# Transformer stack of feed-forward, gated MLP, latent attention and mixed-attention blocks

A Trainium2 kernel in Tile, and a series of changes to it. Each change is traced through the code, then its result is given.

Two generators, one per tile of 128 tokens, walk through the same layers, and each `yield` takes one weight chunk. The driver fetches each chunk into a ring, splits it into a high and a low part, hands it to stream 0, and hands it to stream 1 six steps later. Every product with a weight chunk is three matmuls into PSUM, while the vector, scalar and GPSIMD engines do normalisation, activations, softmax and the splits. Work queued with `later` is traced a counted number of chunks after it is queued, so the order in which code is traced fixes which value each read sees. Tile slots are taken at first write and come free when the traced reads and writes are done, and semaphores are generated from those dependencies.

## The inputs

The reference program's inputs, by name, type and shape:

~~~text
x: float32 [1, 256, 1024]
positions: int32 [1, 256]
ffn_pre_g: float32 [2, 2, 1024]
ffn_post_g: float32 [2, 2, 1024]
ffn_w_gate: float32 [2, 2, 1024, 2816]
ffn_w_up: float32 [2, 2, 1024, 2816]
ffn_w_down: float32 [2, 2, 2816, 1024]
mix_pre_g: float32 [2, 1024]
mix_post_g: float32 [2, 1024]
gmlp_w_in: float32 [1, 1024, 4096]
gmlp_ln_g: float32 [1, 2048]
gmlp_ln_b: float32 [1, 2048]
gmlp_w_s: float32 [1, 16, 128, 128]
gmlp_b_s: float32 [1, 16, 128]
gmlp_w_out: float32 [1, 2048, 1024]
kv_norm_g: float32 [1024]
w_dkv: float32 [1024, 320]
kv_a_norm_g: float32 [256]
w_ukv: float32 [256, 2048]
mla_w_dq: float32 [1, 1024, 512]
mla_q_norm_g: float32 [1, 512]
mla_w_uq: float32 [1, 512, 1536]
mla_w_o: float32 [1, 1024, 1024]
g_mix_2: float32 [1, 1024]
w_in_2: float32 [1, 1024, 5128]
b_forget_2: float32 [1, 8]
g_ret_norm_2: float32 [1, 512]
w_ret_o_2: float32 [1, 512, 1024]
g_fox_q_2: float32 [1, 64]
g_fox_k_2: float32 [1, 64]
w_fox_o_2: float32 [1, 512, 1024]
w_out_2: float32 [1, 1024, 1024]
g_ffn_2: float32 [1, 1024]
w_gate_2: float32 [1, 1024, 2816]
w_up_2: float32 [1, 1024, 2816]
w_down_2: float32 [1, 2816, 1024]
~~~

## The kernel

This version passes the check below. Parts that the changes do not touch are left out, as marked.

~~~python
from contextlib import ExitStack
import numpy as np
import concourse.bass as bass
import concourse.tile as tile
from concourse import mybir
from concourse._compat import with_exitstack
F32 = mybir.dt.float32
F32R = mybir.dt.float32r
I32 = mybir.dt.int32
AF = mybir.ActivationFunctionType
ALU = mybir.AluOpType
AX = mybir.AxisListType
P = 128
D = 1024
KD = D // P
FF = 2816
NG = FF // 256
HALF = 2048
NH = 8
E = 1024
LAG = 6
AHEAD = 5
RING = 10
RAW = 3
URGENT = 400
RMS_EPS = 1e-6
LN_EPS = 1e-5
NEG = -1e30
GC = {}
_o = 0
for _n, _k in (
    ("ffn0", 8), ("ffn1", 8), ("ffn2", 8), ("ffn3", 8), ("mix0", 8), ("mix1", 8),
    ("kv", 8), ("kva", 2), ("qn", 4), ("mix2", 8), ("ffn4", 8), ("ret", 4), ("foxq", 1), ("foxk", 1),
):
    GC[_n] = _o
    _o += _k
NGC = _o
TWO_PI = 2.0 * np.pi
GRID = 4096.0
MAGIC = 12582912.0
CC = {}
# ... lines 42 to 47 left out
NCC = _o
DC = {}
# ... lines 50 to 56 left out
NDC = _o
# ... lines 58 to 82 left out
def angle_parts():
    out = []
    for e in (24, 16, 8):
        m = float(np.fmod(2.0 ** e, TWO_PI))
        if m > np.pi:
            m -= TWO_PI
        hi = float(np.round(m * GRID) / GRID)
        out.append((e, hi, m - hi))
    c1 = float(np.round(TWO_PI * GRID) / GRID)
    return out, c1, TWO_PI - c1
@with_exitstack
def body(ctx: ExitStack, tc: tile.TileContext, a: dict, out: bass.AP, stop=None, dbg=None):
    nc = tc.nc
    V, S, G, PE = nc.vector, nc.scalar, nc.gpsimd, nc.tensor
    base = ctx.enter_context(tc.tile_pool(name="base", bufs=1))
    ring = ctx.enter_context(tc.tile_pool(name="ring", bufs=1))
    psg = ctx.enter_context(tc.tile_pool(name="psg", bufs=2, space=bass.MemoryType.PSUM))
    psa = ctx.enter_context(tc.tile_pool(name="psa", bufs=1, space=bass.MemoryType.PSUM))
    pst = ctx.enter_context(tc.tile_pool(name="pst", bufs=2, space=bass.MemoryType.PSUM))
    def f32(x):
        return x.bitcast(F32)
    cst = base.tile([P, NCC], F32, name="cst")
    nc.sync.dma_start(cst[:, :P], a["c1"][:, :P])
    gain = base.tile([P, NGC], F32, name="gain")
    ident = cst[:, slice(*CC["ident"])]
    mask = cst[:, slice(*CC["mask"])]
    tri = cst[:, slice(*CC["tri"])]
    hp = base.tile([P, 1], F32, name="hp")
    hn = base.tile([P, 8], F32, name="hn")
    V.memset(hp, 0.5)
    V.memset(hn, -0.5)
    def small(n=1, tag=None, bufs=8):
        return base.tile([P, n], F32, name="sm", tag=tag or f"sm{n}", bufs=bufs)
    def pow_(o, i, up=False):
        n = o.shape[-1]
        G.tensor_tensor(o, i, hp if up else hn[:, :n], op=ALU.pow)
    chunks = []
    for ph in a["phases"]:
        chunks += ph
    loaded = {}
    def fetch(i):
        if i >= len(chunks) or i in loaded:
            return
        src, n = chunks[i]
        raw = ring.tile([P, E], F32, name="raw", bufs=RAW)
        nc.sync.dma_start(raw[:, :n], src)
        hi = ring.tile([P, E], F32R, name="hi", bufs=RING)
        lo = ring.tile([P, E], F32R, name="lo", bufs=RING)
        split(hi[:, :n], lo[:, :n], raw[:, :n])
        loaded[i] = (hi, lo)
    def mm3(o, l, r, start, stop_):
        PE.matmul(o, l[0], r[0], start=start, stop=False)
        PE.matmul(o, l[0], r[1], start=False, stop=False)
        PE.matmul(o, l[1], r[0], start=False, stop=stop_)
    def sl(pair, *idx):
        return tuple(x[idx] for x in pair)
    def urgent():
        return tc.high_priority(offset=URGENT)
    def view(pair, n, k):
        return tuple(x[:, :n].rearrange("p (k c) -> p k c", k=k) for x in pair)
    def rows(key, n, tag, bufs, pool=base, scale=None):
        if key not in shared:
            r = pool.tile([P, n], F32, name=tag, tag=tag, bufs=bufs)
            nc.sync.dma_start(r, a[key[0]][key[1]:key[1] + 1, key[2]:key[2] + n].to_broadcast([P, n]))
            if scale is not None:
                G.tensor_scalar(r, r, scale, None, op0=ALU.mult)
            shared[key] = r
        return shared[key]
    shared = {}
    class St:
        pass
    def later(st, n, fn, *args):
        st.later.append([n + 1, fn, args])
    def touch(x):
        G.tensor_copy(x[:, 0:1], sts[-1].mark)
        return x
    def load_x(t):
        st = St()
        st.t, st.rot, st.later = t, 2, []
        st.h = base.tile([P, D], F32, name=f"h{t}")
        for q in range(2):
            c = slice(512 * q, 512 * q + 512)
            nc.sync.dma_start(st.h[:, c], a["x"][t * P:(t + 1) * P, c])
        return st
    def transposes(st, src, ngroup):
        tr = pst.tile([P, 4, P], F32, name="tr")
        for k in range(4):
            PE.transpose(tr[:, k, :], src[:, (4 * ngroup + k) * P:(4 * ngroup + k + 1) * P], ident)
        return tr
    def xt_tiles(st):
        hi = base.tile([P, KD, P], F32R, name=f"xth{st.t}")
        lo = base.tile([P, KD, P], F32R, name=f"xtl{st.t}")
        return hi, lo
    def gained(hi, lo, tr, k0, g0, n=4):
        y = base.tile([P, 4, P], F32, name="y", tag="pt", bufs=2)[:, :n]
        g = gain[:, g0:g0 + n].unsqueeze(2).to_broadcast([P, n, P])
        V.tensor_tensor(y, tr[:, :n, :], g, op=ALU.mult)
        split(hi[:, k0:k0 + n, :], lo[:, k0:k0 + n, :], y)
    def make_xt(st, src, g0, tiles=None):
        hi, lo = tiles or xt_tiles(st)
        for q in range(2):
            tr = transposes(st, src, q)
            gained(hi, lo, tr, 4 * q, g0 + 4 * q)
        return hi, lo
    def junk():
        return base.tile([P, D], mybir.dt.bfloat16, name="junk", tag="junk", bufs=1)
    def norm_stats(st, src, v):
        x2 = small()
        S.activation(junk(), src, AF.Square, accum_out=x2)
        t = st.t
        st.w, st.c, st.ch, st.cc = (base.tile([P, 1], F32, name=n, tag=f"{n}{t}", bufs=2) for n in ("w", "c", "ch", "cc"))
        V.tensor_scalar(st.w, x2, 1.0 / D, RMS_EPS, op0=ALU.mult, op1=ALU.add)
        st.w1 = st.w
        if v is not None:
            st.w1 = small(tag=f"w1{t}", bufs=2)
            V.tensor_copy(st.w1, st.w)
            V.tensor_tensor(st.w, st.w, v, op=ALU.mult)
        pow_(st.c, st.w)
        V.tensor_scalar(st.ch, st.c, 0.5, None, op0=ALU.mult)
        V.tensor_tensor(st.cc, st.c, st.c, op=ALU.mult)
    def prepare(name, row, beta, nxt):
        pg = base.tile([P, D], F32, name="pg")
        gn = base.tile([P, D], F32, name="gn")
        nc.sync.dma_start(touch(pg), a[name][row:row + 1, :].to_broadcast([P, D]))
        nc.sync.dma_start(touch(gn), a["pre"][nxt:nxt + 1, :].to_broadcast([P, D]))
        for st in sts:
            st.x = base.tile([P, D], F32, name=f"x{st.t}")
        for k in range(0, D, 256):
            c = slice(k, k + 256)
            for st in sts:
                G.tensor_tensor(st.x[:, c], st.h[:, c], gn[:, c], op=ALU.mult)
            G.tensor_scalar(pg[:, c], pg[:, c], 32.0 * beta, None, op0=ALU.mult)
            G.tensor_tensor(gn[:, c], gn[:, c], pg[:, c], op=ALU.mult)
        shared["pg"] = pg, gn
    def post(st, eps):
        pg, pgg = shared["pg"]
        x, acc = st.x, st.acc
        halves = [(q, slice(512 * q, 512 * q + 512)) for q in range(2)]
        ss = small(2)
        jk = junk()
        hi, lo = xt_tiles(st)
        tmp = [base.tile([P, 512], F32, name="pt", tag="pt", bufs=2) for q in range(2)]
        with urgent():
            for q, c in halves:
                S.activation(jk[:, c], acc[q], AF.Square, accum_out=ss[:, q:q + 1])
                V.tensor_tensor(tmp[q], acc[q], pgg[:, c], op=ALU.mult)
            v = small()
            V.tensor_scalar(v, ss[:, 0:1], ss[:, 1:2], eps, op0=ALU.add, op1=ALU.add)
            s = small()
            pow_(s, v, up=True)
            trs = []
            for q, c in halves:
                V.scalar_tensor_tensor(x[:, c], x[:, c], s, tmp[q], op0=ALU.mult, op1=ALU.add)
                tr = transposes(st, x, q)
                S.copy(hi[:, 4 * q:4 * q + 4, :], tr)
                V.tensor_tensor(lo[:, 4 * q:4 * q + 4, :], tr, f32(hi[:, 4 * q:4 * q + 4, :]), op=ALU.subtract)
            r = small()
            V.reciprocal(r, s)
            for q, c in halves:
                V.scalar_tensor_tensor(tmp[q], acc[q], r, pg[:, c], op0=ALU.mult, op1=ALU.mult)
                G.tensor_tensor(st.h[:, c], st.h[:, c], tmp[q], op=ALU.add)
            norm_stats(st, st.h, v)
        st.xt = hi, lo
    def plain(st, x, g0):
        st.xt = make_xt(st, x, g0)
        norm_stats(st, x, None)
    def acc_tile(st):
        return [psa.tile([P, 512], F32, name=f"a{st.t}{q}") for q in range(2)]
    def g_tile():
        return psg.tile([P, 512], F32, name="g")
    def own(st, q):
        return psa.tile([P, 512], F32, name=f"a{st.t}{q}")
    def rot(st):
        st.rot = (st.rot + 1) % 3
        return g_tile() if st.rot == 2 else own(st, st.rot)
    def split(hi, lo, src):
        S.copy(hi, src)
        V.tensor_tensor(lo, src, f32(hi), op=ALU.subtract)
    def rows_gemm(acc, lhs, w, k, first, last):
        for q in range(2):
            mm3(acc[q], sl(lhs, slice(None), k), sl(w, slice(None), slice(512 * q, 512 * q + 512)), first, last)
    def unit(st, ps, lhs=None, nq=4, nk=2, n=512):
        for q in range(nq):
            w = yield
            k_gemm(ps, lhs or st.xt, w, nk * q, q == 0, q == nq - 1, nk, n)
    def k_gemm(o, lhs, w, k0, first, last, nk, n):
        w = view(w, nk * n, nk)
        for k in range(nk):
            mm3(o, sl(lhs, slice(None), k0 + k), sl(w, slice(None), k), first and k == 0, last and k == nk - 1)
    def ffn(st, inner={}):
        fts = {}
        def up(j):
            ps = g_tile()
            yield from unit(st, ps)
            th = base.tile([P, 256], F32, name="th", tag="th", bufs=2)
            S.activation(th, ps[:, :256], AF.Tanh, scale=st.ch)
            V.scalar_tensor_tensor(th, th, 1.0, ps[:, :256], op0=ALU.add, op1=ALU.mult)
            f = base.tile([P, 256], F32, name="f", tag="f", bufs=2)
            V.scalar_tensor_tensor(f, th, st.cc, ps[:, 256:], op0=ALU.mult, op1=ALU.mult)
            fts[j] = f
            st.mark = f[:, 0:1]
            later(st, 2, turn, j)
        def turn(j):
            f = fts[j]
            tr = pst.tile([P, 4, P], F32, name="tr")
            for k in range(2):
                PE.transpose(tr[:, k, :], f[:, k * P:(k + 1) * P], ident)
            hi = base.tile([P, 2, P], F32R, name="fth", tag="fth", bufs=3)
            lo = base.tile([P, 2, P], F32R, name="ftl", tag="ftl", bufs=3)
            split(hi, lo, tr[:, :2, :])
            fts[j] = hi, lo
        def down(j):
            if j == 0:
                st.acc = acc_tile(st)
            for k in range(2):
                w = yield
                f = fts[j]
                rows_gemm(st.acc, f, w, k, j + k == 0, j == NG - 1 and k == 1)
        for j in range(NG):
            yield from up(j)
            if j:
                yield from down(j - 1)
            if callable(inner.get(j)):
                inner[j]()
            elif j in inner:
                yield from inner[j]
        yield from down(NG - 1)
    def gmlp(st, pool):
        t = st.t
        def gelu(o, ps):
            S.activation(o, ps, AF.Square, scale=st.c)
            G.tensor_scalar(o, o, 0.044715, 1.0, op0=ALU.mult, op1=ALU.add)
            V.scalar_tensor_tensor(o, ps, st.c, o, op0=ALU.mult, op1=ALU.mult)
            S.activation(o, o, AF.Tanh, scale=float(np.sqrt(2.0 / np.pi)))
            V.scalar_tensor_tensor(o, o, 1.0, ps, op0=ALU.add, op1=ALU.mult)
        wst, bst, lg, lb = shared["ws"]
        st.w4 = small(tag="w4", bufs=2)
        V.tensor_scalar(st.w4, st.w, 4.0 * D * RMS_EPS, None, op0=ALU.mult)
        z = pool.tile([P, HALF], F32, name=f"z{t}")
        stats = pool.tile([P, 4, 6], F32, name=f"bn{t}")
        for j in range(4):
            ps = own(st, j % 2)
# ... lines 325 to 327 left out
            V.bn_stats(stats[:, j, :], z[:, c])
        mv = small(2)
        V.bn_aggr(mv, stats)
        ve = small()
        V.scalar_tensor_tensor(ve, st.w, 4.0 * LN_EPS, mv[:, 1:2], op0=ALU.mult, op1=ALU.add)
        r = small()
        pow_(r, ve)
        mr = small()
        V.scalar_tensor_tensor(mr, mv[:, 0:1], -1.0, r, op0=ALU.mult, op1=ALU.mult)
        for j in range(4):
            c = slice(512 * j, 512 * j + 512)
            S.activation(z[:, c], z[:, c], AF.Identity, bias=mr, scale=r)
            G.tensor_tensor(z[:, c], z[:, c], lg[:, c], op=ALU.mult)
            V.tensor_tensor(z[:, c], z[:, c], lb[:, c], op=ALU.add)
        gts = {}
        if t:
            prepare("mix_post_g", 0, 1.0, 1)
        def gate(j):
            ps = g_tile()
            yield from unit(st, ps)
            u = pool.tile([P, 512], F32, name="u", tag="u", bufs=2)
            gelu(u, ps)
            gts[j] = u
            later(st, 3 if j == 0 else 2, spatial, j)
            later(st, 4, turn, j)
        def spatial(j):
            u = gts[j]
            sv = pst.tile([P, 4, P], F32, name="tr")
            for k in range(4):
                gi = 4 * j + k
                PE.matmul(sv[:, k, :], wst[:, gi, :], z[:, gi * P:(gi + 1) * P], start=True, stop=True)
            for k in range(4):
                gi = 4 * j + k
                V.scalar_tensor_tensor(u[:, k * P:(k + 1) * P], sv[:, k, :], bst[:, gi:gi + 1],
                                       u[:, k * P:(k + 1) * P], op0=ALU.add, op1=ALU.mult)
        def turn(j):
            tr = transposes(st, gts[j], 0)
            hi = pool.tile([P, 4, P], F32R, name="gth", tag="gth", bufs=2)
            lo = pool.tile([P, 4, P], F32R, name="gtl", tag="gtl", bufs=2)
            split(hi, lo, tr)
            gts[j] = hi, lo
        def down(j):
            if j == 0:
                st.acc = acc_tile(st)
            for k in range(4):
                w = yield
                rows_gemm(st.acc, gts[j], w, k, j + k == 0, j == 3 and k == 3)
# ... lines 375 to 379 left out
    def gmlp_consts(pool):
        wst = pool.tile([P, 16, P], F32, name="wst")
        nc.sync.dma_start(touch(wst.rearrange("p g t -> p (g t)")), a["ws"])
        bst = pool.tile([P, 16], F32, name="bst")
        nc.sync.dma_start(bst, a["bs"])
        lg, lb = (pool.tile([P, HALF], F32, name=n) for n in ("lng", "lnb"))
        nc.sync.dma_start(touch(lg), a["gmlp_ln_g"].to_broadcast([P, HALF]))
        nc.sync.dma_start(touch(lb), a["gmlp_ln_b"].to_broadcast([P, HALF]))
        for j in range(4):
            G.tensor_tensor(wst[:, 4 * j:4 * j + 4, :], wst[:, 4 * j:4 * j + 4, :],
                            tri.unsqueeze(1).to_broadcast([P, 4, P]), op=ALU.mult)
        shared["ws"] = wst, bst, lg, lb
    def rope_tables():
        parts, c1, c2 = angle_parts()
        pi = base.tile([P, 2], I32, name="posi")
        nc.sync.dma_start(pi, a["positions"])
        pf = base.tile([P, 2], F32, name="posf")
        V.tensor_copy(pf, pi)
        tm = base.tile([P, 512], F32, name="rp", tag="pt", bufs=2)
        ra, rh, rl, rt, rd = (tm[:, 64 * k:64 * k + 64] for k in range(5))
        invf = cst[:, slice(*CC["invf"])]
        for t in range(2):
            V.tensor_scalar(ra[:, 32 * t:32 * t + 32], invf, pf[:, t:t + 1], None, op0=ALU.mult)
        def rnd(o, i, unit):
            V.tensor_scalar(o, i, MAGIC * unit, None, op0=ALU.add)
            V.tensor_scalar(o, o, -MAGIC * unit, None, op0=ALU.add)
        first = True
        for e, hi, lo in parts:
            rnd(rt, ra, 2.0 ** e)
            V.tensor_tensor(ra, ra, rt, op=ALU.subtract)
            if first:
                V.tensor_scalar(rh, rt, hi * 2.0 ** -e, None, op0=ALU.mult)
                V.tensor_scalar(rl, rt, lo * 2.0 ** -e, None, op0=ALU.mult)
            else:
                V.scalar_tensor_tensor(rh, rt, hi * 2.0 ** -e, rh, op0=ALU.mult, op1=ALU.add)
                V.scalar_tensor_tensor(rl, rt, lo * 2.0 ** -e, rl, op0=ALU.mult, op1=ALU.add)
# ... lines 416 to 428 left out
        tab = base.tile([P, 2, 2, 2, 32], F32, name="tab")
# ... lines 430 to 438 left out
        shared["tab"] = tab
    def rope(o, x, tmp, cos2, sin2, n):
        def b(z):
            return z.unsqueeze(1).to_broadcast([P, n, z.shape[-1]])
        V.tensor_tensor(tmp[:, :, 0:32], x[:, :, 32:64], b(sin2[:, 0:32]), op=ALU.mult)
        V.tensor_tensor(tmp[:, :, 32:64], x[:, :, 0:32], b(sin2[:, 32:64]), op=ALU.mult)
        V.tensor_tensor(x, x, b(cos2), op=ALU.mult)
        V.tensor_tensor(o, x, tmp, op=ALU.add)
    def softmax(st, pool, ps, nh, nk, scale):
        p = pool.tile([P, nh, nk], F32, name="p", tag="p", bufs=3)
        m = mask[:, 256 - nk:].unsqueeze(1).to_broadcast([P, nh, nk])
        V.scalar_tensor_tensor(p, ps.rearrange("p (h k) -> p h k", h=nh), scale, m, op0=ALU.mult, op1=ALU.add)
        mx = small(nh)
        V.tensor_reduce(out=mx, in_=p, axis=AX.X, op=ALU.max)
        V.tensor_scalar(mx, mx, -1.0, None, op0=ALU.mult)
        sm = small(nh)
        for h in range(nh):
            S.activation(p[:, h, :], p[:, h, :], AF.Exp, bias=mx[:, h:h + 1], accum_out=sm[:, h:h + 1])
        rs = small(nh)
        V.reciprocal(rs, sm)
        V.tensor_tensor(p, p, rs.unsqueeze(2).to_broadcast([P, nh, nk]), op=ALU.mult)
        return p.rearrange("p h k -> p (h k)")
    def turned(pool, pf):
        tr = pst.tile([P, 4, P], F32, name="tr")
        for k in range(4):
            PE.transpose(tr[:, k, :], pf[:, k * P:(k + 1) * P], ident)
        pt = pool.tile([P, 4, P], F32, name="pt", tag="pt", bufs=2)
        S.copy(pt, tr)
        return pt
    def heads(b, n):
        m = 4 // n
        return [b // m + 2 * (b % m * n + i) for i in range(n)]
    def kv_shared(pool):
        if "kT" not in shared:
            shared["kT"] = pool.tile([P, NH, 2 * P], F32, name="kT")
            shared["kr"] = pool.tile([P, 2 * P], F32, name="kr")
            shared["v"] = []
            for n, k in (("kva", 256), ("qn", 512)):
                shared[n] = pool.tile([P, k], F32, name=n)
                nc.sync.dma_start(touch(shared[n]), a[n].to_broadcast([P, k]))
        return shared["kT"], shared["kr"], shared["v"]
    def latent(st, pool):
# ... lines 481 to 493 left out
        cn = pool.tile([P, 512], F32, name="cn", tag="tmp", bufs=3)
# ... lines 495 to 500 left out
        def turn():
            tr = pst.tile([P, 4, P], F32, name="tr")
            for k in range(2):
                PE.transpose(tr[:, k, :], cn[:, k * P:(k + 1) * P], ident)
            PE.transpose(tr[:, 2, :], cn[:, 384:512], ident)
            st.cT = tuple(pool.tile([P, 2, P], F32R, name=n + str(t)) for n in ("cth", "ctl"))
            split(*st.cT, tr[:, :2, :])
            V.tensor_copy(kr[:, tk], tr[:, 2, :])
        later(st, 3, turn)
    def keys_values(st, pool):
        t = st.t
        kT, kr, v = kv_shared(pool)
        tk = slice(t * P, (t + 1) * P)
        def turn(b, kk):
            tr = transposes(st, kk, 0)
            S.copy(kT[:, 4 * b:4 * b + 4, tk], tr)
        for b in range(2):
            ps = rot(st)
            yield from unit(st, ps, st.cT, 1)
            kk = pool.tile([P, 512], F32, name="kk", tag="tmp", bufs=3)
            S.copy(kk, ps)
            later(st, 1, turn, b, kk)
        v.append(pool.tile([P, D], F32, name=f"v{t}", tag=f"xkl{t}"))
        for b in range(2):
            ps = rot(st)
            yield from unit(st, ps, st.cT, 1)
            S.copy(v[t][:, 512 * b:512 * b + 512], ps)
    def mla(st, pool):
# ... lines 529 to 537 left out
        qd = pool.tile([P, 512], F32, name="qd", tag="tmp", bufs=3)
        with urgent():
            S.activation(junk()[:, :512], ps, AF.Square, accum_out=s1)
            ew = small()
            V.tensor_scalar(ew, st.w, RMS_EPS, None, op0=ALU.mult)
            f = small()
            V.scalar_tensor_tensor(f, s1, 1.0 / 512, ew, op0=ALU.mult, op1=ALU.add)
            pow_(f, f)
            V.scalar_tensor_tensor(qd, ps, f, shared["qn"], op0=ALU.mult, op1=ALU.mult)
        qn = xt_tiles(st)
        def turn_q():
            with urgent():
                split(qn[0][:, :4, :], qn[1][:, :4, :], transposes(st, qd, 0))
        later(st, 2, turn_q)
        if t:
            later(st, 5, prepare, "mix_post_g", 1, 1.0, 4)
        yield from keys_values(st, pool)
        ps = rot(st)
        yield from unit(st, ps, qn, 2)
        qr = pool.tile([P, 512], F32, name="qr", tag="qr", bufs=1)
        S.copy(qr, ps)
        qt = pool.tile([P, 512], F32, name="qt", tag="tmp", bufs=3)
# ... lines 560 to 562 left out
        qrT = pool.tile([P, 4, P], F32, name=f"qrT{t}")
        def turn_r():
            S.copy(qrT, transposes(st, qr, 0))
        later(st, 2, turn_r)
        qT = pool.tile([P, 2, 4, P], F32, name=f"qT{t}", tag=f"xkh{t}")
        hb = 4 // (t + 1)
        ps_ = {}
        def scores(b):
            ps = rot(st)
            for i, h in enumerate(heads(b, hb)):
                o = ps[:, i * nk:(i + 1) * nk]
                PE.matmul(o, qT[:, h % 2, h // 2, :], kT[:, h, :nk], start=True, stop=False)
                r = slice(64 * (h % 2), 64 * (h % 2) + 64)
                PE.matmul(o, qrT[r, h // 2, :], kr[r, :nk], start=False, stop=True)
            ps_[b] = softmax(st, pool, ps, hb, nk, float(192.0 ** -0.5))
        def values(b):
            hs = heads(b, hb)
            pt = turned(pool, ps_[b])
            po = pst.tile([P, 4, P], F32, name="tr")
            for i, h in enumerate(hs):
                for k in range(t + 1):
                    PE.matmul(po[:, i, :], v[k][:, h * P:(h + 1) * P], pt[:, i * (t + 1) + k, :],
                              start=k == 0, stop=k == t)
            hr = slice(hs[0], hs[-1] + 1, 2)
            split(st.oT[0][:, hr, :], st.oT[1][:, hr, :], po[:, :hb, :])
        def turn_n(g, qq):
            S.copy(qT[:, g], transposes(st, qq, 0))
            nb = 4 // hb
            if g:
                st.oT = xt_tiles(st)
            for b in range(nb):
                scores(g * nb + b)
                if g:
                    values(b)
            if g:
                for b in range(nb):
                    values(nb + b)
        for g in range(2):
            ps = rot(st)
            yield from unit(st, ps, qn, 2)
            qq = pool.tile([P, 512], F32, name="qq", tag="tmp", bufs=3)
# ... lines 604 to 613 left out
    def block2(st, pool):
        t = st.t
        if "dcst" not in shared:
            dcst = pool.tile([P, NDC], F32, name="dcst")
            nc.sync.dma_start(touch(dcst), a["c2"])
            shared["dcst"] = dcst
            wfr = pool.tile([P, 64], F32, name="wfr")
            nc.sync.dma_start(wfr, a["w2f"])
            wf = tuple(pool.tile([P, 64], F32R, name=n) for n in ("wfh", "wfl"))
            split(*wf, wfr)
            shared["wf"] = wf
            fg = pool.tile([P, 1], F32, name="fg")
            V.tensor_scalar(fg, gain[:, GC["foxq"]:GC["foxq"] + 1], 0.125, None, op0=ALU.mult)
            shared["fg"] = fg
            shared["kfT"] = pool.tile([P, 4, 2 * P], F32, name="kfT")
        dcst, wf, fg, kfT = (shared[k] for k in ("dcst", "wf", "fg", "kfT"))
        D_ = lambda n: dcst[:, slice(*DC[n])]
        tk = slice(t * P, (t + 1) * P)
        nk = (t + 1) * P
        v8 = lambda z: z.rearrange("p (n c) -> p n c", n=8)
        def next_unit(ps=None):
            ps = rot(st) if ps is None else ps
            yield from unit(st, ps)
            return ps
        st.rot = 2
        def normed(ps, dst, sc):
            z = pool.tile([P, 512], F32, name="zq", tag="zq", bufs=2)
            S.activation(z, ps, AF.Copy, scale=st.c)
            sq = pool.tile([P, 512], F32, name="sq", tag="tmp", bufs=3)
            G.tensor_tensor(sq, z, z, op=ALU.mult)
            s8 = small(8)
            V.tensor_reduce(out=s8, in_=v8(sq), axis=AX.X, op=ALU.add)
            V.tensor_scalar(s8, s8, 1.0 / 64, RMS_EPS, op0=ALU.mult, op1=ALU.add)
            r8 = small(8)
            pow_(r8, s8)
            V.tensor_tensor(v8(z), v8(z), r8.unsqueeze(2).to_broadcast([P, 8, 64]), op=ALU.mult)
            def turn():
                S.activation(dst, transposes(st, z, 0), AF.Copy, scale=sc)
            later(st, 3, turn)
        ps = yield from next_unit()
        qfT = pool.tile([P, 4, P], F32, name=f"qfT{t}", tag=f"qfT{t}")
# ... lines 655 to 667 left out
        lf = pool.tile([P, 8], F32, name=f"lf{t}")
# ... lines 669 to 673 left out
        vf = pool.tile([P, 512], F32, name=f"vf{t}", tag=f"vf{t}")
        S.activation(vf, ps, AF.Copy, scale=st.c)
        shared["vf", t] = vf
        of = base.tile([P, 2, 4, P], F32R, name="of", tag=("pg", "gn")[t])
# ... lines 678 to 680 left out
        def scores(b):
# ... lines 682 to 684 left out
            for i, h in enumerate(hs):
                o = ps[:, i * nk:(i + 1) * nk]
                lt = pool.tile([P, P], F32, name="lt", tag="lt", bufs=2)
                G.tensor_scalar(lt, tri, lf[:, h:h + 1], None, op0=ALU.mult)
                PE.matmul(o, qfT[r, h // 2, :], kfT[r, h // 2, :nk], start=True, stop=False)
                if t:
                    l0 = pool.tile([P, P], F32, name="l0", tag="lt", bufs=2)
                    G.tensor_copy(l0, shared["lf", 0][:, h:h + 1].to_broadcast([P, P]))
                    PE.matmul(o[:, :P], l0, D_("sgt")[:, P:], start=False, stop=False)
                PE.matmul(o, lt, D_("sgt")[:, 2 * P - nk:], start=False, stop=True)
            with urgent():
                ps_[b] = softmax(st, pool, ps, hb, nk, 1.0)
        def values(b):
            hs = heads(b, hb)
            r = slice(64 * (hs[0] % 2), 64 * (hs[0] % 2) + 64)
            pt = turned(pool, ps_[b])
            po = pst.tile([P, 4, P], F32, name="tr")
            for i, h in enumerate(hs):
                for k in range(t + 1):
                    PE.matmul(po[r, i, :], shared["vf", k][:, h * 64:(h + 1) * 64],
                              pt[:, i * (t + 1) + k, :], start=k == 0, stop=k == t)
            hr = slice(hs[0] // 2, hs[-1] // 2 + 1)
            split(ofT[0][r, hr, :], ofT[1][r, hr, :], po[r, :hb, :])
# ... lines 708 to 711 left out
        qk = pool.tile([P, 512], F32, name="qk", tag="tmp", bufs=3)
        S.activation(qk, ps, AF.Copy, scale=st.c)
        V.tensor_scalar(qk[:, 256:], qk[:, 256:], 0.125, None, op0=ALU.mult)
        rt = pool.tile([P, 512], F32, name="rt", tag="tmp", bufs=3)
        rope(v8(qk), v8(qk), v8(rt), D_(f"cc{t}"), D_(f"ss{t}"), 8)
        qkT = pool.tile([P, 4, P], F32, name="qkT", tag="qkT", bufs=1)
        kq = pool.tile([P, 256], F32, name="kq", tag="kz")
# ... lines 719 to 722 left out
        def turn_qk():
            S.copy(qkT, transposes(st, qk, 0))
            if t:
                V.tensor_tensor(kq, qkT[:, 0:2, :].rearrange("p a b -> p (a b)"), D_("xi"), op=ALU.mult)
        later(st, 3, turn_qk)
        ps = yield from next_unit()
        vr = pool.tile([P, 512], F32, name="vr", tag="vr", bufs=2)
        S.activation(vr, ps, AF.Copy, scale=st.c)
        orr = pool.tile([P, 512], F32, name="orr", tag="orr", bufs=2)
        sT = pool.tile([P, 4, P], F32, name="sT", tag="sT", bufs=1)
        def retain():
            if t == 0:
                shared["state"] = state = pool.tile([P, 2, P], F32, name="state")
                for b in range(2):
                    r = slice(64 * b, 64 * b + 64)
                    pk = pst.tile([P, 4, P], F32, name="tr")
# ... lines 739 to 742 left out
            for b in range(2):
                r = slice(64 * b, 64 * b + 64)
                pss = pst.tile([P, 4, P], F32, name="tr")
# ... lines 746 to 748 left out
        def retained():
            for b in range(2):
                r = slice(64 * b, 64 * b + 64)
                hs = heads(2 * b, 2)
                po = pst.tile([P, 4, P], F32, name="tr")
                bn = pool.tile([P, 2, 6], F32, name="bn2", tag="bn2", bufs=2)
                mv = pool.tile([P, 2, 2], F32, name="mv2", tag="mv2", bufs=2)
# ... lines 756 to 772 left out
        gt = pool.tile([P, 512], F32, name="gt2", tag="tmp", bufs=3)
# ... lines 774 to 776 left out
        orT = base.tile([P, 2, 4, P], F32R, name="orT", tag=f"x{t}")
        orT = orT[:, 0], orT[:, 1]
        def turn_o():
            V.tensor_tensor(orr, orr, gt, op=ALU.mult)
            gained(*orT, transposes(st, orr, 0), 0, GC["ret"])
        later(st, 3, turn_o)
        m = tuple(pool.tile([P, 512], F32, name="m", tag=n + str(t)) for n in ("qfT", "vf"))
        for i in range(2):
            z = m
            if i:
                xx = base.tile([P, D], F32, name=f"x{t}")
# ... lines 788 to 813 left out
    def enter(name):
        if name not in pools:
            pools[name] = [tc.alloc_tile_pool(name=name, bufs=1), 0]
        return pools[name][0]
    def leave(name):
        pools[name][1] += 1
        if pools[name][1] == 2:
            pools[name][0].release()
    def store(st, src):
        nc.sync.dma_start(out[st.t * P:(st.t + 1) * P, :], src)
    def stream(st):
        plain(st, st.h, GC["ffn0"])
        steps = [
            ("ffn", "ffn_post_g", 0, 0.5),
            ("gmlp", "mix_post_g", 0, 1.0),
            ("ffn", "ffn_post_g", 1, 0.5),
            ("ffn", "ffn_post_g", 2, 0.5),
            ("mla", "mix_post_g", 1, 1.0),
            ("ffn", "ffn_post_g", 3, 0.5),
        ]
        for i, (kind, name, row, beta) in enumerate(steps):
            inner = {}
            if st.t and kind == "ffn":
                inner[3] = lambda n=name, r=row, b=beta, i=i: prepare(n, r, b, i)
            elif i == 0:
                inner[5] = rope_tables
            if kind == "ffn":
                if i == 3:
                    inner[2] = latent(st, pools["mla"][0])
                yield from ffn(st, inner)
                st.eps = 4.0 * D * RMS_EPS
            elif kind == "gmlp":
                pool = enter("gmlp")
                if "ws" not in shared:
                    gmlp_consts(pool)
                yield from gmlp(st, pool)
                st.eps = st.w4
            else:
                yield from mla(st, pools["mla"][0])
                st.eps = D * RMS_EPS
            post(st, st.eps)
            if kind == "gmlp":
                leave("gmlp")
            if kind == "mla":
                leave("mla")
            if i == 2:
                pool = enter("mla")
                tiles = tuple(pool.tile([P, KD, P], F32R, name=n + str(st.t), tag=n + str(st.t)) for n in ("xkh", "xkl"))
                st.xkv = make_xt(st, st.h, GC["kv"], tiles)
                st.wkv, st.ckv = small(tag="wkv", bufs=2), small(tag="ckv", bufs=2)
                V.tensor_copy(st.wkv, st.w1)
                pow_(st.ckv, st.w1)
            if stop == i:
                store(st, st.h)
                if i in (2, 3):
                    leave("mla")
                return
        pool = enter("b2")
        yield from block2(st, pool)
        leave("b2")
        if stop == 6:
            store(st, st.h)
            return
        yield from ffn(st)
        for q in range(2):
            c = slice(512 * q, 512 * q + 512)
            V.scalar_tensor_tensor(st.h[:, c], st.acc[q], 0.5, st.h[:, c], op0=ALU.mult, op1=ALU.add)
            nc.sync.dma_start(out[st.t * P:(st.t + 1) * P, c], st.h[:, c])
    sts = [load_x(0)]
    nc.sync.dma_start(gain, a["gains"])
    fetch(0)
    fetch(1)
    sts.append(load_x(1))
    for i in range(2, AHEAD):
        fetch(i)
    nc.sync.dma_start(cst[:, P:], a["c1"][:, P:])
    gens = [stream(st) for st in sts]
    live = [True, True]
    n = len(chunks)
    done = [0, 0]
    def advance(t, w):
        try:
            if w is None:
                next(gens[t])
            else:
                gens[t].send(w)
        except StopIteration:
            live[t] = False
        st = sts[t]
        if w is not None:
            for item in list(st.later):
                item[0] -= 1
                if item[0] == 0:
                    st.later.remove(item)
                    item[1](*item[2])
    advance(0, None)
    advance(1, None)
    for s in range(n + LAG):
        fetch(s + AHEAD)
        if s < n:
            assert live[0]
            advance(0, loaded[s])
        if s >= LAG:
            assert live[1]
            advance(1, loaded.pop(s - LAG))
    assert not any(live) and not any(st.later for st in sts)
def layout(i):
    c = np.ascontiguousarray
    o = {}
    def cols(w, unit, nk=2):
        k, n = w.shape
        return c(w.reshape(k // (P * nk), nk, P, n // unit, unit).transpose(3, 0, 2, 1, 4)).reshape(-1, P, nk * unit)
    def rowsw(w):
        return w.reshape(-1, P, w.shape[1])
    def gu(g, u):
        both = np.stack([g.reshape(D, NG, 256), u.reshape(D, NG, 256)], 2).reshape(D, NG * 512)
        return cols(both, 512)
# ... lines 931 to 970 left out
def phases(aps):
    def ch(name, idx):
        w = aps[name]
        return w[idx], w.shape[-1]
    def run(name, first, n):
        return [ch(name, k) for k in range(first, first + n)]
    def ffn(n, inner={}):
        r = []
        for j in range(NG):
            r += run(f"gu{n}", 4 * j, 4)
            if j:
                r += run(f"dn{n}", 2 * j - 2, 2)
            r += inner.get(j, [])
        return r + run(f"dn{n}", 2 * NG - 2, 2)
    gm = run("win", 16, 16)
    for j in range(4):
        gm += run("win", 4 * j, 4)
        if j:
            gm += run("wgo", 4 * j - 4, 4)
    gm += run("wgo", 12, 4)
    ml = run("wdq", 0, 4) + run("wukv", 0, 4) + run("wuqr", 0, 2) + run("wuq", 0, 4) + run("wo", 0, 8)
    b2 = run("w2", 0, 24)
    b2 += run("w2", 24, 8) + run("wro", 0, 4)
    b2 += run("w2", 32, 8) + run("wfo", 0, 4)
    b2 += run("wout", 0, 8)
    return [ffn(0), gm, ffn(1), ffn(2, {2: run("wdkv", 0, 4)}), ml, ffn(3), b2, ffn(4)]
def kernel(**inputs):
    import concourse.bacc as bacc
    from concourse.bass_utils import run_bass_kernel_spmd
    arrays = layout({k: np.asarray(v) for k, v in inputs.items()})
    nc = bacc.Bacc("TRN2", target_bir_lowering=False, num_devices=1)
    aps = {
        k: nc.dram_tensor(f"in_{k}", v.shape, mybir.dt.from_np(v.dtype), kind="ExternalInput").ap()
        for k, v in arrays.items()
    }
    out = nc.dram_tensor("out_0", (2 * P, D), F32, kind="ExternalOutput").ap()
    aps["phases"] = phases(aps)
    with tile.TileContext(nc) as tc:
        body(tc, aps, out)
    r = run_bass_kernel_spmd(nc, [{f"in_{k}": v for k, v in arrays.items()}], core_ids=[0])
    return r.results[0]["out_0"].reshape(1, 2 * P, D)
~~~

## The check

Each version is built for the chip and then run in the instruction-level simulator with its race detector on. The run must end, and the outputs must be finite and agree with the reference within bounds. A version can fail by a data race (a PSUM bank conflict among them), a semaphore race, a deadlock, NaN or inf, wrong values, a read of memory that it has not written, or a refusal by the build. The simulator fills memory that was never written with NaN and refuses most reads of bytes that still belong to an earlier tile. Tile gives a tile its slot at its first write; tiles of one tag take their slots in the order in which the code first writes them, while other ready work may be reordered; a deadlock over slots is found when the kernel is built.

## Change 1, to the kernel above

~~~diff
--- before.py
+++ after.py
@@ -244,8 +244,9 @@
             norm_stats(st, st.h, v)
         st.xt = hi, lo
     def plain(st, x, g0):
-        st.xt = make_xt(st, x, g0)
-        norm_stats(st, x, None)
+        with tc.high_priority(offset=0 if st.t else URGENT):
+            st.xt = make_xt(st, x, g0)
+        later(st, 0, norm_stats, st, x, None)
     def acc_tile(st):
         return [psa.tile([P, 512], F32, name=f"a{st.t}{q}") for q in range(2)]
     def g_tile():
@@ -269,7 +270,7 @@
         w = view(w, nk * n, nk)
         for k in range(nk):
             mm3(o, sl(lhs, slice(None), k0 + k), sl(w, slice(None), k), first and k == 0, last and k == nk - 1)
-    def ffn(st, inner={}):
+    def ffn(st, inner={}, last=False):
         fts = {}
         def up(j):
             ps = g_tile()
@@ -287,8 +288,9 @@
             tr = pst.tile([P, 4, P], F32, name="tr")
             for k in range(2):
                 PE.transpose(tr[:, k, :], f[:, k * P:(k + 1) * P], ident)
-            hi = base.tile([P, 2, P], F32R, name="fth", tag="fth", bufs=3)
-            lo = base.tile([P, 2, P], F32R, name="ftl", tag="ftl", bufs=3)
+            pool, n = (enter("last"), 6) if last and j > 5 else (base, 3)
+            hi = pool.tile([P, 2, P], F32R, name="fth", tag="fth", bufs=n)
+            lo = pool.tile([P, 2, P], F32R, name="ftl", tag="ftl", bufs=n)
             split(hi, lo, tr[:, :2, :])
             fts[j] = hi, lo
         def down(j):
~~~

The change issues `make_xt` in `plain` at raised priority for the first stream, defers `norm_stats` through `later`, and adds an unused-by-default `last` option to `ffn` that takes `fth` and `ftl` from another pool. Two things are to be checked: whether the deferred `norm_stats` runs before `st.ch` and `st.cc` are read and while `x` is unchanged, and whether the reprioritised `tr` and `pt` tiles still get slots.

`later(st, 0, norm_stats, st, x, None)` appends an item with count `n + 1`, which is 1. `advance` counts items down only when `w is not None`, after `gens[t].send(w)`. The opening `advance(t, None)` traces `make_xt` and stops at the first `w = yield` of `up(0)`. The first weight issues the products for `q == 0`, and the item then reaches zero. `unit` takes four chunks, so `scale=st.ch` and the use of `st.cc` are traced in the fourth send, three sends after both are written. In the printed call `x` is `st.h`, filled by `load_x`; `post` adds to it after the feed-forward's 66 chunks, so the deferred read sees the loaded values.

Each `make_xt` writes two `tr` and two `pt` tiles, and each tag has two slots. Priority moves ready work, but first writes stay in code order: stream 0's pair, then stream 1's. Stream 0's tiles are read by `gained` and `split`, which need `st.h`, `ident`, `gain` and that stream's own outputs. None of these comes from stream 1, so every slot comes free.

With `last=False`, `turn` selects `(base, 3)` and never evaluates `enter("last")`.

Verdict: it passes the check.

Result: the version passed the check.

## Change 2, to the kernel above

~~~diff
--- before.py
+++ after.py
@@ -207,12 +207,13 @@
         nc.sync.dma_start(touch(gn), a["pre"][nxt:nxt + 1, :].to_broadcast([P, D]))
         for st in sts:
             st.x = base.tile([P, D], F32, name=f"x{st.t}")
-        for k in range(0, D, 256):
-            c = slice(k, k + 256)
+        def part(c):
             for st in sts:
-                G.tensor_tensor(st.x[:, c], st.h[:, c], gn[:, c], op=ALU.mult)
-            G.tensor_scalar(pg[:, c], pg[:, c], 32.0 * beta, None, op0=ALU.mult)
-            G.tensor_tensor(gn[:, c], gn[:, c], pg[:, c], op=ALU.mult)
+                V.tensor_tensor(st.x[:, c], st.h[:, c], gn[:, c], op=ALU.mult)
+            V.tensor_scalar(pg[:, c], pg[:, c], 32.0 * beta, None, op0=ALU.mult)
+            V.tensor_tensor(gn[:, c], gn[:, c], pg[:, c], op=ALU.mult)
+        for k in range(4):
+            later(sts[1], 1 + k, part, slice(256 * k, 256 * k + 256))
         shared["pg"] = pg, gn
     def post(st, eps):
         pg, pgg = shared["pg"]
@@ -904,8 +905,8 @@
             for item in list(st.later):
                 item[0] -= 1
                 if item[0] == 0:
-                    st.later.remove(item)
                     item[1](*item[2])
+            st.later = [item for item in st.later if item[0] > 0]
     advance(0, None)
     advance(1, None)
     for s in range(n + LAG):
~~~

The change moves the arithmetic of `prepare` from `G` to `V`, spreads it over four deferred `part` calls on `sts[1]`, and rebuilds `st.later` after its loop. Two things are to be checked: whether all four `part` calls precede each stream's `post`, which reads `st.x`, `pg` and `gn`, and whether items appended to `st.later` while the loop runs are kept and each run once.

`later(sts[1], 1 + k, part, ...)` queues counts 2 to 5. In a feed-forward, `inner[3]` calls `prepare` inside stream 1's send of chunk 22 (26 where `latent` adds four). That advance counts once, so the parts follow the next four chunks. Stream 0, six ahead, is then at 32 (36) of 66 (70) chunks, and its `post` comes at the end. In `gmlp` the parts follow chunks 17 to 20; stream 0 is at 26 of 48. In `mla`, `prepare` is queued with chunk 4 and count 6, so it runs after chunk 9 and the parts follow chunks 11 to 14. Stream 0 is then at 20 of 22. Every `post` reads finished slices, and each `part` reads `gn` into both `st.x` before overwriting it.

The `mla` call runs `prepare` inside the loop over `list(st.later)`. Its four appends go to the same `st.later` object, outside the snapshot, with counts of at least 2. The rebuild keeps every count above zero and drops items that have just reached zero. New items survive, and each item runs once.

Verdict: it passes the check.

Result: the version passed the check.

## Change 3, to the kernel above

~~~diff
--- before.py
+++ after.py
@@ -318,6 +318,9 @@
         wst, bst, lg, lb = shared["ws"]
         st.w4 = small(tag="w4", bufs=2)
         V.tensor_scalar(st.w4, st.w, 4.0 * D * RMS_EPS, None, op0=ALU.mult)
+        ca, cb = small(tag="ca", bufs=2), small(tag="cb", bufs=2)
+        V.tensor_scalar(ca, st.c, float(np.sqrt(0.044715)), None, op0=ALU.mult)
+        V.tensor_scalar(cb, st.c, float(np.sqrt(2.0 / np.pi)), None, op0=ALU.mult)
         z = pool.tile([P, HALF], F32, name=f"z{t}")
         stats = pool.tile([P, 4, 6], F32, name=f"bn{t}")
         for j in range(4):
@@ -332,13 +335,12 @@
         V.scalar_tensor_tensor(ve, st.w, 4.0 * LN_EPS, mv[:, 1:2], op0=ALU.mult, op1=ALU.add)
         r = small()
         pow_(r, ve)
-        mr = small()
-        V.scalar_tensor_tensor(mr, mv[:, 0:1], -1.0, r, op0=ALU.mult, op1=ALU.mult)
+        def affine(j):
+            c = slice(512 * j, 512 * j + 512)
+            V.scalar_tensor_tensor(z[:, c], z[:, c], mv[:, 0:1], lg[:, c], op0=ALU.subtract, op1=ALU.mult)
+            V.scalar_tensor_tensor(z[:, c], z[:, c], r, lb[:, c], op0=ALU.mult, op1=ALU.add)
         for j in range(4):
-            c = slice(512 * j, 512 * j + 512)
-            S.activation(z[:, c], z[:, c], AF.Identity, bias=mr, scale=r)
-            G.tensor_tensor(z[:, c], z[:, c], lg[:, c], op=ALU.mult)
-            V.tensor_tensor(z[:, c], z[:, c], lb[:, c], op=ALU.add)
+            later(st, 2 * j + 1, affine, j)
         gts = {}
         if t:
             prepare("mix_post_g", 0, 1.0, 1)
@@ -640,7 +642,7 @@
             z = pool.tile([P, 512], F32, name="zq", tag="zq", bufs=2)
             S.activation(z, ps, AF.Copy, scale=st.c)
             sq = pool.tile([P, 512], F32, name="sq", tag="tmp", bufs=3)
-            G.tensor_tensor(sq, z, z, op=ALU.mult)
+            S.activation(sq, ps, AF.Square, scale=st.c)
             s8 = small(8)
             V.tensor_reduce(out=s8, in_=v8(sq), axis=AX.X, op=ALU.add)
             V.tensor_scalar(s8, s8, 1.0 / 64, RMS_EPS, op0=ALU.mult, op1=ALU.add)
~~~

The change replaces the layer-norm loop in `gmlp` with deferred `affine` calls on `V`, adds the scalars `ca` and `cb`, and computes `sq` from `ps` on `S`. Two things are to be checked: whether `affine(j)` is issued before `spatial(j)` reads that slice of `z`, and whether `mv` and `r` keep their `small` slots until the last `affine` has read them.

`later(st, 2 * j + 1, affine, j)` queues counts 2, 4, 6 and 8 in the send of the sixteenth `win` chunk. That advance counts once, so `affine(0)` to `affine(3)` run after chunks 17, 19, 21 and 23. By the order in `phases`, the gates end at chunks 20, 24, 32 and 40, and the counts 4, 3, 3, 3 put `spatial(0)` to `spatial(3)` after chunks 23, 26, 34 and 42. `spatial(j)` reads columns `512 * j` to `512 * j + 511` of `z`, the slice `affine(j)` wrote, so each write is traced before its read. The algebra is unchanged: `(z - mean) * lg * r + lb`.

`r` has tag `sm1` and `mv` has tag `sm2`, with eight slots each. While stream 0 goes from chunk 16 to 23, stream 1 goes from 10 to 17 and adds one `mv`, one `ve` and one `r`. While stream 1 goes from 16 to 23, stream 0 is in gate, spatial and down work on tiles such as `u` and `gth`. Neither scalar's slot is wanted before `affine(3)`.

`ca` and `cb` have their own tags, one tile per stream in two slots. `sq` is `(st.c * ps)` squared, equal to `z * z`.

Verdict: it passes the check.

Result: the version passed the check.

## Change 4, to the kernel above

~~~diff
--- before.py
+++ after.py
@@ -110,6 +110,7 @@
     hp = base.tile([P, 1], F32, name="hp")
     hn = base.tile([P, 8], F32, name="hn")
     V.memset(hp, 0.5)
+    S.activation(base.tile([P, 1], F32, name="first"), hp, AF.Tanh)
     V.memset(hn, -0.5)
     def small(n=1, tag=None, bufs=8):
         return base.tile([P, n], F32, name="sm", tag=tag or f"sm{n}", bufs=bufs)
@@ -128,7 +129,9 @@
         nc.sync.dma_start(raw[:, :n], src)
         hi = ring.tile([P, E], F32R, name="hi", bufs=RING)
         lo = ring.tile([P, E], F32R, name="lo", bufs=RING)
-        split(hi[:, :n], lo[:, :n], raw[:, :n])
+        step = n // 2 if i < 2 else n
+        for k in range(0, n, step):
+            split(hi[:, k:k + step], lo[:, k:k + step], raw[:, k:k + step])
         loaded[i] = (hi, lo)
     def mm3(o, l, r, start, stop_):
         PE.matmul(o, l[0], r[0], start=start, stop=False)
@@ -160,10 +163,11 @@
         st = St()
         st.t, st.rot, st.later = t, 2, []
         st.h = base.tile([P, D], F32, name=f"h{t}")
-        for q in range(2):
-            c = slice(512 * q, 512 * q + 512)
-            nc.sync.dma_start(st.h[:, c], a["x"][t * P:(t + 1) * P, c])
+        load_half(st, 0)
         return st
+    def load_half(st, q):
+        c = slice(512 * q, 512 * q + 512)
+        nc.sync.dma_start(st.h[:, c], a["x"][st.t * P:(st.t + 1) * P, c])
     def transposes(st, src, ngroup):
         tr = pst.tile([P, 4, P], F32, name="tr")
         for k in range(4):
~~~

The change adds an early `Tanh` activation, splits the first two weight chunks in halves, and moves the loading of `st.h` into `load_half`, which `load_x` calls for half 0. Two things are to be checked: whether the stepped `split` calls cover all `n` columns of `hi` and `lo`, and whether both halves of `st.h` are written before `plain` reads them.

`step = n // 2 if i < 2 else n` applies to chunks 0 and 1, whose width is 1024: `unit` views them as `nk * n`, 2 times 512. The loop gives `k` equal to 0 and 512, and the two `split` calls write columns 0 to 1023 of `hi` and `lo`. Later chunks use one call of width `n`. The weights are covered, and the `Tanh` reads `hp` after its memset.

`load_x` creates `st.h` with 1024 columns and calls `load_half(st, 0)`, whose slice is 0 to 511. The driver then runs `load_x(0)`, the `gain` DMA, `fetch(0)`, `fetch(1)`, `load_x(1)`, the other fetches, the `cst` DMA and `advance(0, None)`. That list holds one DMA into `h0`, for half 0.

`advance(0, None)` enters `plain(st, st.h, GC["ffn0"])`. `transposes(st, src, 1)` reads columns 512 to 1023, and `norm_stats` squares all 1024. Both reads reach columns of `h0` that have no writer. `h1` has the same gap, but its `plain` is traced after stream 0's. Bytes that nothing wrote enter the transposes and the normalisation.

Verdict: it reads memory that it has not written, or goes out of bounds.

Result: the version read memory that it had not written, or went out of bounds.

~~~text
RuntimeError: Attempt to read data for sbuf tensor h0_79 (id: 11) accessed memory that's partially uninitialized
~~~

## Change 5, on top of change 1

~~~diff
--- before.py
+++ after.py
@@ -22,6 +22,7 @@
 AHEAD = 5
 RING = 10
 RAW = 3
+WARM = 10
 URGENT = 400
 RMS_EPS = 1e-6
 LN_EPS = 1e-5
@@ -107,9 +108,14 @@
     ident = cst[:, slice(*CC["ident"])]
     mask = cst[:, slice(*CC["mask"])]
     tri = cst[:, slice(*CC["tri"])]
+    cold = base.tile([P, 512], mybir.dt.bfloat16, name="junk", tag="junk", bufs=1)
+    V.memset(cold, 0.0)
+    for _ in range(WARM):
+        PE.matmul(psg.tile([P, 512], F32, name="g"), cold[:, :P], cold, start=True, stop=True)
     hp = base.tile([P, 1], F32, name="hp")
     hn = base.tile([P, 8], F32, name="hn")
     V.memset(hp, 0.5)
+    S.activation(base.tile([P, 1], F32, name="first"), hp, AF.Tanh)
     V.memset(hn, -0.5)
     def small(n=1, tag=None, bufs=8):
         return base.tile([P, n], F32, name="sm", tag=tag or f"sm{n}", bufs=bufs)
@@ -128,7 +134,9 @@
         nc.sync.dma_start(raw[:, :n], src)
         hi = ring.tile([P, E], F32R, name="hi", bufs=RING)
         lo = ring.tile([P, E], F32R, name="lo", bufs=RING)
-        split(hi[:, :n], lo[:, :n], raw[:, :n])
+        step = n // 2 if i < 2 else n
+        for k in range(0, n, step):
+            split(hi[:, k:k + step], lo[:, k:k + step], raw[:, k:k + step])
         loaded[i] = (hi, lo)
     def mm3(o, l, r, start, stop_):
         PE.matmul(o, l[0], r[0], start=start, stop=False)
@@ -160,10 +168,11 @@
         st = St()
         st.t, st.rot, st.later = t, 2, []
         st.h = base.tile([P, D], F32, name=f"h{t}")
-        for q in range(2):
-            c = slice(512 * q, 512 * q + 512)
-            nc.sync.dma_start(st.h[:, c], a["x"][t * P:(t + 1) * P, c])
+        load_half(st, 0)
         return st
+    def load_half(st, q):
+        c = slice(512 * q, 512 * q + 512)
+        nc.sync.dma_start(st.h[:, c], a["x"][st.t * P:(st.t + 1) * P, c])
     def transposes(st, src, ngroup):
         tr = pst.tile([P, 4, P], F32, name="tr")
         for k in range(4):
@@ -876,17 +885,22 @@
         if stop == 6:
             store(st, st.h)
             return
-        yield from ffn(st)
-        for q in range(2):
-            c = slice(512 * q, 512 * q + 512)
-            V.scalar_tensor_tensor(st.h[:, c], st.acc[q], 0.5, st.h[:, c], op0=ALU.mult, op1=ALU.add)
-            nc.sync.dma_start(out[st.t * P:(st.t + 1) * P, c], st.h[:, c])
+        yield from ffn(st, last=True)
+        leave("last")
+        for q in range(4):
+            c = slice(256 * q, 256 * q + 256)
+            V.scalar_tensor_tensor(st.h[:, c], st.acc[q // 2][:, 256 * (q % 2):256 * (q % 2) + 256], 0.5, st.h[:, c],
+                                   op0=ALU.mult, op1=ALU.add)
+            (S if q % 2 else nc.sync).dma_start(out[st.t * P:(st.t + 1) * P, c], st.h[:, c])
     sts = [load_x(0)]
     nc.sync.dma_start(gain, a["gains"])
     fetch(0)
+    load_half(sts[0], 1)
     fetch(1)
+    fetch(2)
     sts.append(load_x(1))
-    for i in range(2, AHEAD):
+    load_half(sts[1], 1)
+    for i in range(3, AHEAD):
         fetch(i)
     nc.sync.dma_start(cst[:, P:], a["c1"][:, P:])
     gens = [stream(st) for st in sts]
@@ -906,12 +920,13 @@
             for item in list(st.later):
                 item[0] -= 1
                 if item[0] == 0:
-                    st.later.remove(item)
                     item[1](*item[2])
+            st.later = [item for item in st.later if item[0] > 0]
     advance(0, None)
-    advance(1, None)
     for s in range(n + LAG):
         fetch(s + AHEAD)
+        if s == 3:
+            advance(1, None)
         if s < n:
             assert live[0]
             advance(0, loaded[s])
~~~

The change adds warm-up matmuls and an early `Tanh`, loads `st.h` by halves, starts the second stream at `s == 3`, and runs the final `ffn` with `last=True` and quarter-width stores. Two things are to be checked: whether `fth` and `ftl` in the `last` pool stay valid until both streams' `down` has read them, and whether `sts[1]` is loaded and reaches its first `yield` before its first weight.

With `last`, `turn(j)` for `j` from 6 to 10 takes `fth` and `ftl` from `enter("last")`: ten tiles per tag over both streams, six slots. `turn(j)` runs after the second chunk of `down(j - 1)`, and `LAG` equals one six-chunk cycle, so the tiles come as stream 0's 6, its 7, stream 1's 6, then 0's 8, 1's 7, 0's 9, 1's 8. The seventh reuses the slot of stream 0's 6, which `down(6)` read two cycles earlier. `leave("last")` releases the pool at its second call, after stream 1's `ffn` has returned, so both streams' `down` reads are traced by then.

Both `load_half` calls on `sts[1]` precede `gens`. `advance(1, None)` at `s == 3` runs `plain` and stops in `up(0)`; the first weight comes at `s == 6`. The queued `norm_stats` runs after that send, and `st.ch` is read at `s == 9`.

The warm-up reads `cold` after its memset. Each `g` tile is 512 fp32 values, one bank, so two slots turn over. The four stores pair `h` columns `256 * q` with the matching quarter of `st.acc`.

Verdict: it passes the check.

Result: the version passed the check.

## Change 6, on top of change 5

~~~diff
--- before.py
+++ after.py
@@ -190,9 +190,12 @@
     def make_xt(st, src, g0, tiles=None):
         hi, lo = tiles or xt_tiles(st)
         for q in range(2):
-            tr = transposes(st, src, q)
-            gained(hi, lo, tr, 4 * q, g0 + 4 * q)
+            make_half(st, src, g0, (hi, lo), q, 2)
         return hi, lo
+    def make_half(st, src, g0, tiles, q, n=4):
+        tr = transposes(st, src, q)
+        for k in range(0, 4, n):
+            gained(*tiles, tr[:, k:k + n], 4 * q + k, g0 + 4 * q + k, n)
     def junk():
         return base.tile([P, D], mybir.dt.bfloat16, name="junk", tag="junk", bufs=1)
     def norm_stats(st, src, v):
@@ -216,12 +219,13 @@
         nc.sync.dma_start(touch(gn), a["pre"][nxt:nxt + 1, :].to_broadcast([P, D]))
         for st in sts:
             st.x = base.tile([P, D], F32, name=f"x{st.t}")
-        for k in range(0, D, 256):
-            c = slice(k, k + 256)
+        def part(c):
             for st in sts:
-                G.tensor_tensor(st.x[:, c], st.h[:, c], gn[:, c], op=ALU.mult)
-            G.tensor_scalar(pg[:, c], pg[:, c], 32.0 * beta, None, op0=ALU.mult)
-            G.tensor_tensor(gn[:, c], gn[:, c], pg[:, c], op=ALU.mult)
+                V.tensor_tensor(st.x[:, c], st.h[:, c], gn[:, c], op=ALU.mult)
+            V.tensor_scalar(pg[:, c], pg[:, c], 32.0 * beta, None, op0=ALU.mult)
+            V.tensor_tensor(gn[:, c], gn[:, c], pg[:, c], op=ALU.mult)
+        for k in range(4):
+            later(sts[1], 1 + k, part, slice(256 * k, 256 * k + 256))
         shared["pg"] = pg, gn
     def post(st, eps):
         pg, pgg = shared["pg"]
@@ -249,7 +253,7 @@
             V.reciprocal(r, s)
             for q, c in halves:
                 V.scalar_tensor_tensor(tmp[q], acc[q], r, pg[:, c], op0=ALU.mult, op1=ALU.mult)
-                G.tensor_tensor(st.h[:, c], st.h[:, c], tmp[q], op=ALU.add)
+                V.tensor_tensor(st.h[:, c], st.h[:, c], tmp[q], op=ALU.add)
             norm_stats(st, st.h, v)
         st.xt = hi, lo
     def plain(st, x, g0):
@@ -329,6 +333,9 @@
         wst, bst, lg, lb = shared["ws"]
         st.w4 = small(tag="w4", bufs=2)
         V.tensor_scalar(st.w4, st.w, 4.0 * D * RMS_EPS, None, op0=ALU.mult)
+        ca, cb = small(tag="ca", bufs=2), small(tag="cb", bufs=2)
+        V.tensor_scalar(ca, st.c, float(np.sqrt(0.044715)), None, op0=ALU.mult)
+        V.tensor_scalar(cb, st.c, float(np.sqrt(2.0 / np.pi)), None, op0=ALU.mult)
         z = pool.tile([P, HALF], F32, name=f"z{t}")
         stats = pool.tile([P, 4, 6], F32, name=f"bn{t}")
         for j in range(4):
@@ -343,13 +350,12 @@
         V.scalar_tensor_tensor(ve, st.w, 4.0 * LN_EPS, mv[:, 1:2], op0=ALU.mult, op1=ALU.add)
         r = small()
         pow_(r, ve)
-        mr = small()
-        V.scalar_tensor_tensor(mr, mv[:, 0:1], -1.0, r, op0=ALU.mult, op1=ALU.mult)
+        def affine(j):
+            c = slice(512 * j, 512 * j + 512)
+            V.scalar_tensor_tensor(z[:, c], z[:, c], mv[:, 0:1], lg[:, c], op0=ALU.subtract, op1=ALU.mult)
+            V.scalar_tensor_tensor(z[:, c], z[:, c], r, lb[:, c], op0=ALU.mult, op1=ALU.add)
         for j in range(4):
-            c = slice(512 * j, 512 * j + 512)
-            S.activation(z[:, c], z[:, c], AF.Identity, bias=mr, scale=r)
-            G.tensor_tensor(z[:, c], z[:, c], lg[:, c], op=ALU.mult)
-            V.tensor_tensor(z[:, c], z[:, c], lb[:, c], op=ALU.add)
+            later(st, 2 * j + 1, affine, j)
         gts = {}
         if t:
             prepare("mix_post_g", 0, 1.0, 1)
@@ -651,7 +657,7 @@
             z = pool.tile([P, 512], F32, name="zq", tag="zq", bufs=2)
             S.activation(z, ps, AF.Copy, scale=st.c)
             sq = pool.tile([P, 512], F32, name="sq", tag="tmp", bufs=3)
-            G.tensor_tensor(sq, z, z, op=ALU.mult)
+            S.activation(sq, ps, AF.Square, scale=st.c)
             s8 = small(8)
             V.tensor_reduce(out=s8, in_=v8(sq), axis=AX.X, op=ALU.add)
             V.tensor_scalar(s8, s8, 1.0 / 64, RMS_EPS, op0=ALU.mult, op1=ALU.add)
@@ -696,11 +702,11 @@
             for i, h in enumerate(hs):
                 o = ps[:, i * nk:(i + 1) * nk]
                 lt = pool.tile([P, P], F32, name="lt", tag="lt", bufs=2)
-                G.tensor_scalar(lt, tri, lf[:, h:h + 1], None, op0=ALU.mult)
+                V.tensor_scalar(lt, tri, lf[:, h:h + 1], None, op0=ALU.mult)
                 PE.matmul(o, qfT[r, h // 2, :], kfT[r, h // 2, :nk], start=True, stop=False)
                 if t:
                     l0 = pool.tile([P, P], F32, name="l0", tag="lt", bufs=2)
-                    G.tensor_copy(l0, shared["lf", 0][:, h:h + 1].to_broadcast([P, P]))
+                    V.tensor_copy(l0, shared["lf", 0][:, h:h + 1].to_broadcast([P, P]))
                     PE.matmul(o[:, :P], l0, D_("sgt")[:, P:], start=False, stop=False)
                 PE.matmul(o, lt, D_("sgt")[:, 2 * P - nk:], start=False, stop=True)
             with urgent():
@@ -870,7 +876,9 @@
             if i == 2:
                 pool = enter("mla")
                 tiles = tuple(pool.tile([P, KD, P], F32R, name=n + str(st.t), tag=n + str(st.t)) for n in ("xkh", "xkl"))
-                st.xkv = make_xt(st, st.h, GC["kv"], tiles)
+                st.xkv = tiles
+                for q in range(2):
+                    later(st, 5 + 2 * q, make_half, st, st.h, GC["kv"], tiles, q)
                 st.wkv, st.ckv = small(tag="wkv", bufs=2), small(tag="ckv", bufs=2)
                 V.tensor_copy(st.wkv, st.w1)
                 pow_(st.ckv, st.w1)
@@ -991,14 +999,14 @@
         return w[idx], w.shape[-1]
     def run(name, first, n):
         return [ch(name, k) for k in range(first, first + n)]
-    def ffn(n, inner={}):
+    def ffn(n, inner={}, last=False):
         r = []
         for j in range(NG):
             r += run(f"gu{n}", 4 * j, 4)
-            if j:
+            if 0 < j < NG - 2 * last:
                 r += run(f"dn{n}", 2 * j - 2, 2)
             r += inner.get(j, [])
-        return r + run(f"dn{n}", 2 * NG - 2, 2)
+        return r + run(f"dn{n}", 2 * (NG - 1 - 2 * last), 2 + 4 * last)
     gm = run("win", 16, 16)
     for j in range(4):
         gm += run("win", 4 * j, 4)
@@ -1010,7 +1018,7 @@
     b2 += run("w2", 24, 8) + run("wro", 0, 4)
     b2 += run("w2", 32, 8) + run("wfo", 0, 4)
     b2 += run("wout", 0, 8)
-    return [ffn(0), gm, ffn(1), ffn(2, {2: run("wdkv", 0, 4)}), ml, ffn(3), b2, ffn(4)]
+    return [ffn(0), gm, ffn(1), ffn(2, {2: run("wdkv", 0, 4)}), ml, ffn(3), b2, ffn(4, last=True)]
 def kernel(**inputs):
     import concourse.bacc as bacc
     from concourse.bass_utils import run_bass_kernel_spmd
~~~

The change defers the `prepare`, `affine` and `xkv` work through `later`, moves several `G` operations to `V` or `S`, and reorders the last feed-forward's chunks in `phases`. Two things are to be checked: whether both deferred `make_half` calls fill `st.xkv` before `latent` reads it, and whether `ffn` with `last=True` consumes `gu4` and `dn4` chunks in the order `phases` lists them.

`later(st, 5 + 2 * q, make_half, ...)` queues counts 6 and 8 in the send that ends the third step. That advance counts once, so the halves run after chunks 5 and 7 of the next feed-forward. `inner[2]` starts `latent` after `up(2)` and `down(1)`, sixteen chunks in. Both halves of `st.xkv` are written first, from an `st.h` that `post` changes at the end of that step.

For `ffn(4, last=True)`, `phases` drops the `dn4` pair at `j` 9 and 10 and appends six at the end. After 52 matching chunks it lists `gu4` 36 to 39, `gu4` 40 to 43, then `dn4` 16 to 21. The generator `ffn` still tests `if j:`; its `last` only picks a pool. It runs `up(9)`, `down(8)`, `up(10)`, `down(9)`, `down(10)`.

So `down(8)` multiplies by `gu4` 40 and 41, and `up(10)` takes `gu4` 42, 43 and `dn4` 16, 17. Both kinds are 1024 wide and both orders have 66 chunks, so the tiles fit and the generators finish. `st.acc` holds sums over the wrong weights, and the last loop adds half of it to `st.h` and stores that in both streams.

Verdict: it gives wrong values.

Result: the version gave wrong values.

~~~text
output 0 (1, 256, 1024): relative error 5.677e-01 (under 2e-2 is asked for); farthest at (0, 146, 648): -92.93317413330078 for 43.133544921875
~~~

## Change 7, to the kernel above

~~~diff
--- before.py
+++ after.py
@@ -395,8 +395,8 @@
         nc.sync.dma_start(pi, a["positions"])
         pf = base.tile([P, 2], F32, name="posf")
         V.tensor_copy(pf, pi)
-        tm = base.tile([P, 512], F32, name="rp", tag="pt", bufs=2)
-        ra, rh, rl, rt, rd = (tm[:, 64 * k:64 * k + 64] for k in range(5))
+        tm = [base.tile([P, 256], F32, name="th", tag="th", bufs=2), base.tile([P, 256], F32, name="f", tag="f", bufs=2)]
+        ra, rh, rl, rt, rd = (tm[k // 4][:, 64 * (k % 4):64 * (k % 4) + 64] for k in range(5))
         invf = cst[:, slice(*CC["invf"])]
         for t in range(2):
             V.tensor_scalar(ra[:, 32 * t:32 * t + 32], invf, pf[:, t:t + 1], None, op0=ALU.mult)
@@ -456,7 +456,7 @@
             S.activation(p[:, h, :], p[:, h, :], AF.Exp, bias=mx[:, h:h + 1], accum_out=sm[:, h:h + 1])
         rs = small(nh)
         V.reciprocal(rs, sm)
-        V.tensor_tensor(p, p, rs.unsqueeze(2).to_broadcast([P, nh, nk]), op=ALU.mult)
+        G.tensor_tensor(p, p, rs.unsqueeze(2).to_broadcast([P, nh, nk]), op=ALU.mult)
         return p.rearrange("p h k -> p (h k)")
     def turned(pool, pf):
         tr = pst.tile([P, 4, P], F32, name="tr")
@@ -549,8 +549,6 @@
             with urgent():
                 split(qn[0][:, :4, :], qn[1][:, :4, :], transposes(st, qd, 0))
         later(st, 2, turn_q)
-        if t:
-            later(st, 5, prepare, "mix_post_g", 1, 1.0, 4)
         yield from keys_values(st, pool)
         ps = rot(st)
         yield from unit(st, ps, qn, 2)
~~~

The change places the `rope_tables` scratch in tiles tagged `th` and `f`, moves the `softmax` normalisation to `G`, and removes the deferred `prepare` call from `mla`. Two things are to be checked: whether the `f` scratch tile can get a slot while both streams' `f` tiles await `turn`, and whether `post` after `mla` reads `pg`, `gn` and `st.x` prepared for that step.

`rope_tables` runs in stream 0's send of chunk 34, just before `turn(5)`. Stream 0's `f` for `j` 5 and stream 1's for `j` 4 are both written and unread, and tag `f` has two slots. The scratch tile, third in order, needs the slot of the first. That tile is read by `PE.transpose(tr[:, k, :], f[:, k * P:(k + 1) * P], ident)` in `turn(5)`, which uses `f`, `ident` and a `tr` slot, none made by `rope_tables`. The transposes proceed, the slot comes free, and no circle forms.

`post` takes `pg, pgg = shared["pg"]` and `st.x`. For step 4 the deleted call prepared `mix_post_g` row 1, factor 32, and `pre` row 4. The preceding `prepare` is stream 1's `inner[3]` in step 3: `ffn_post_g` row 2, factor `32.0 * 0.5`, `pre` row 3. Step 5's runs after both streams' `mla`.

Both `post` calls after `mla` therefore scale `st.acc` by step 3's gains. They also update `st.x` in place, which step 3's `post` already multiplied by its own `s`. The tiles are still live, so the reads are legal. `st.h` and `st.xt` are wrong from there to the output.

Verdict: it gives wrong values.

Result: the version gave wrong values.

~~~text
output 0 (1, 256, 1024): relative error 7.124e-01 (under 2e-2 is asked for); farthest at (0, 12, 703): 119.99684143066406 for -42.698272705078125
~~~
